# A change to a kernel

A Trainium2 kernel in raw Bass. Each change is traced through the code before it is run; then its result is given, and at the end why.

## The inputs

From the reference program:

~~~python
D_MODEL = 1024
BATCH = 1
SEQ = 256
DEPTH = 4
HEAD_DIM = 128
N_HEADS = D_MODEL // HEAD_DIM
N_DIFF_HEADS = D_MODEL // (2 * HEAD_DIM)
D_FF = 2816
ROPE_THETA = 500000.0
ROT_DIM = HEAD_DIM // 4
Q_BLOCK = 128
N_MIXERS = 3
EPS = 1e-6
NEG = -1e30
SB_NEG = -1e4
N_SB = (DEPTH + 2) // 3
N_DIFF = (DEPTH + 1) // 3
N_FOX = DEPTH // 3
kernel_name = "hybrid_sb_diff_fox_macaron"
F32 = jnp.float32
_drawn_inputs = setup_inputs
def setup_inputs(seed: int = 0) -> dict:
    key = jax.random.key(seed)
    ks = jax.random.split(key, 13)
    D, F = D_MODEL, D_FF
    x = jax.random.normal(ks[0], (BATCH, SEQ, D), F32)
    norm_g = 1.0 + 0.02 * jax.random.normal(ks[1], (DEPTH, 3, D), F32)
    final_g = 1.0 + 0.02 * jax.random.normal(ks[2], (D,), F32)
    ffn_w_gate = jax.random.normal(ks[3], (DEPTH, 2, D, F), F32) * D ** -0.5
    ffn_w_up = jax.random.normal(ks[4], (DEPTH, 2, D, F), F32) * D ** -0.5
    ffn_w_down = jax.random.normal(ks[5], (DEPTH, 2, F, D), F32) * F ** -0.5
    w_qkv = jax.random.normal(ks[6], (DEPTH, D, 3 * D), F32) * D ** -0.5
    w_o = jax.random.normal(ks[7], (DEPTH, D, D), F32) * D ** -0.5
    diff_lambda = 0.1 * jax.random.normal(ks[8], (N_DIFF, 4, HEAD_DIM), F32)
    diff_subln_g = 1.0 + 0.02 * jax.random.normal(ks[9], (N_DIFF, 2 * HEAD_DIM), F32)
    fox_w_f = jax.random.normal(ks[10], (N_FOX, D, N_HEADS), F32) * 0.5 * D ** -0.5
    fox_b_f = 2.0 + 0.1 * jax.random.normal(ks[11], (N_FOX, N_HEADS), F32)
    return {"x": x, "norm_g": norm_g, "final_g": final_g,
            "ffn_w_gate": ffn_w_gate, "ffn_w_up": ffn_w_up, "ffn_w_down": ffn_w_down,
            "w_qkv": w_qkv, "w_o": w_o,
            "diff_lambda": diff_lambda, "diff_subln_g": diff_subln_g,
            "fox_w_f": fox_w_f, "fox_b_f": fox_b_f}
def setup_inputs(seed=0):
    import zlib
    import numpy as np
    out = dict(_drawn_inputs(seed))
    spreads = {}
    factors = {'final_g': 7.805, 'diff_subln_g': 14.876, 'fox_b_f': 31.064, 'fox_w_f': 8.0}
    for name, (base, spread) in spreads.items():
        noise = np.random.default_rng([zlib.crc32(name.encode()), seed]).standard_normal(out[name].shape)
        drawn = base * np.exp(spread * noise) if base else spread * noise
        out[name] = __import__('jax').numpy.asarray(drawn.astype(out[name].dtype))
    for name, factor in factors.items():
        out[name] = (out[name] * factor).astype(out[name].dtype)
    return out
~~~

## The kernel

This version passes the check below. Parts that the changes do not touch are left out, as marked.

~~~python
import math
from contextlib import ExitStack
import numpy as np
import concourse.bass as bass
from concourse import mybir
F32 = mybir.dt.float32
F32R = mybir.dt.float32r
ALU = mybir.AluOpType
ACT = mybir.ActivationFunctionType
AX_X = mybir.AxisListType.X
P = 128
D, T, FF, DEPTH = 1024, 256, 2816, 4
HD = 128
DT = D // P
TB = T // P
COLS = 256
CHUNK = DT * COLS
HALF = CHUNK // 2
UNITS = FF // COLS
SEVEN = 2, 4, 7, 9
PLAIN = [s for s in range(UNITS) if s not in SEVEN and s - 1 not in SEVEN]
PAIRS = D // COLS
FFN_CHUNKS = 3 * UNITS + 3 * len(SEVEN)
ATT_CHUNKS = 4 * PAIRS
CHUNKS = DEPTH * (2 * FFN_CHUNKS + ATT_CHUNKS)
NORMS = 3 * DEPTH + 1
V_BANK = 2, 3, 2, 0
APART = 1, 2, 0, 3
BANKS = 4
HALF_D = D // 2
# ... lines 31 to 35 left out
RAW = 5
# ... lines 37 to 39 left out
EPS = 1e-6
# ... lines 41 to 43 left out
STICK, DIFF, FOX = range(3)
KINDS = [i % 3 for i in range(DEPTH)]
LAM_INIT = 0.8 - 0.6 * math.exp(-0.3 * KINDS.index(DIFF))
ROT = 32
# ... lines 48 to 51 left out
ATT_ORDER = ([("v", 0), ("v", 1), ("q", 0), ("k", 0), ("v", 2), ("v", 3), ("q", 1), ("k", 1)]
             + [x for j in range(2, PAIRS) for x in (("q", j), ("k", j), ("o", j - 2))]
             + [("o", PAIRS - 2), ("o", PAIRS - 1)])
FORMS = "t3", "t2", "t4"
PARTS = "b11", "t1", "t2", "b21", "t3", "t4", "b22"
def chained(s):
    return s in SEVEN and s - 2 in SEVEN
def pair_order(s):
# ... lines 60 to 72 stand in the diff
    order = []
    for s in range(UNITS):
        if s in SEVEN:
            order += pair_order(s)
        elif s - 1 in SEVEN:
            continue
        elif s - 2 in SEVEN:
            order += [("top", s), ("bottom", s), ("down", s - 2), ("down", s - 1)]
# ... lines 81 to 83 left out
FFN_ORDER = ffn_order()
def constants():
# ... lines 86 to 94 left out
    for at, mask in ((C_STRICT_T, strict), (C_CAUSAL, causal)):
        c[:, at:at + P] = mask
        c[:, at + 2 * P:at + 3 * P] = mask
    half = ROT // 2
    inv = np.float32(500000.0) ** (-np.arange(half, dtype=np.float32) * np.float32(2.0) / np.float32(ROT))
    ang = (np.arange(T, dtype=np.float32)[:, None] * inv[None, :].astype(np.float32)).astype(np.float64).T
    for at, f, sign in ((C_COS, np.cos, 1.0), (C_SIN, np.sin, -1.0)):
# ... lines 102 to 106 left out
    for layer in range(DEPTH):
        for part in range(3):
# ... lines 109 to 113 left out
SUMS, EXTRA = RAW, RAW + 1
def plan():
    uses, loads, users, places = [], [], [], {}
    for layer, n, c0, att, no in phases():
        order = ATT_ORDER if att else FFN_ORDER
        for w, (what, j) in enumerate(order, c0):
# ... lines 120 to 123 left out
            if (what, j) == ("b11", SEVEN[0]) and n == 0:
                loads.append(("b11", 0, 0, SEVEN[0], SUMS, None))
            if (what, j) == ("t1", SEVEN[0]) and n == 0:
                loads.append(("b22", 0, 0, SEVEN[0], EXTRA, None))
            if what == "t1":
                uses.append((what, no, j, SUMS, p + 1))
            elif what == "b22":
                uses.append((what, no, j, EXTRA, p + 1))
            elif what in FORMS:
# ... lines 133 to 138 stand in the diff
                loads.append((load, layer, n % 3, j, r % RAW, users[r - RAW] if r >= RAW else None))
                users.append(("form", len(FORMS) * (p + 1)) if load == "b11" else
                             ("lo", c0 + order.index(("t4", j)) + 1) if load == "b21" else
                             ("lo", c0 + order.index(("t3", j)) + 1) if load == "b12" else ("lo", w + 1))
# ... lines 143 to 154 stand in the diff
LAST_SUM = [c for c, use in enumerate(USES) if use[0] == "t1"][-1]
def trunk(nc, stream, x_in, gains, consts, lam_in, subln_in, wf_in, bf_in, final_in, out):
    with ExitStack() as ctx:
        def sb(name, shape, dt=F32):
            return ctx.enter_context(nc.sbuf_tensor(name, shape, dt))
        def sem(name):
            return ctx.enter_context(nc.semaphore(name))
# ... lines 162 to 168 left out
        final_gain = extra[:, 0, 0:D]
# ... lines 170 to 189 left out
        sums = sb("sums", [P, 2, TB])
        mean = sb("mean", [P, TB])
        r_col = sb("r_col", [P, TB])
# ... lines 193 to 213 left out
        acc = ctx.enter_context(nc.psum_tensor("acc", [P, 4, 512], F32))
# ... lines 215 to 222 left out
        acc_ready = sem("acc_ready")
        x_updated = sem("x_updated")
        turned_psum, turned_ready = sem("turned_psum"), sem("turned_ready")
        xg_hi_ready, xg_ready = sem("xg_hi_ready"), sem("xg_ready")
        squares_ready = sem("squares_ready")
# ... lines 228 to 232 left out
        minus_ready, r_neg_ready, final_loaded = sem("minus_ready"), sem("r_neg_ready"), sem("final_loaded")
        token_sums_ready, token_hi_ready, token_lo_ready = (
            sem("token_sums_ready"), sem("token_hi_ready"), sem("token_lo_ready"))
        part_psum, part_copied, pair_sums_ready = sem("part_psum"), sem("part_copied"), sem("pair_sums_ready")
        pair_silu_ready, pair_h_ready = sem("pair_silu_ready"), sem("pair_h_ready")
# ... lines 238 to 268 left out
        last_gained_ready, last_ready = sem("last_gained_ready"), sem("last_ready")
# ... lines 270 to 280 left out
        squares = [wide_flat[:, (BANKS + i) * HALF_D:(BANKS + i + 1) * HALF_D] for i in range(2)]
        attn = work[:, 2:4, 0:TRI]
        last_gained = wide_flat[:, 0:HALF_D]
# ... lines 284 to 293 left out
        both = lambda a: a.unsqueeze(1).broadcast_to([a.shape[0], 2, a.shape[1]])
# ... lines 295 to 300 left out
        S1, S2, S3, S4 = 1, 0, 4, 2
        def token_hi(i):
            if i in (S1, S2):
                at = 0 if i == S1 else 2
                return scratch_r[:, at:at + 2, 2 * T:2 * TRI]
            at = 5 if i == S3 else 3
            return wide_r[:, at * HALF_D:(at + 1) * HALF_D]
        def token_part(i, k):
            at = 0 if i == S1 else 2 if i == S2 else 5 if i == S3 else 3
# ... lines 310 to 316 left out
        def down(w, c):
            return w[:, c % RING, :].rearrange("p (k n) -> p k n", k=2)
        def x_part(bank):
            return x[:, bank % TB, bank // TB * HALF_D:(bank // TB + 1) * HALF_D]
# ... lines 321 to 326 left out
        def banks_of(n):
            return (0, 2, 1, 3) if n == NORMS - 1 else (0, 1, 2, 3)
# ... lines 329 to 364 left out
        block = ctx.enter_context(nc.Block())
# ... lines 366 to 428 left out
        def _(act):
# ... lines 430 to 452 left out
            def split_to(c):
                while split[0] <= min(c, CHUNKS - 1):
                    hi(split[0])
                    split[0] += 1
            def ffn(layer, n, c0, _, f):
# ... lines 458 to 463 left out
                def token_sums_hi(parts):
                    for i in parts:
                        which = (S3, S1, S2, S4)[i]
                        act.wait_ge(token_sums_ready, BANKS * f + i + 1)
                        source = halves(token_sum(which)) if which in (S1, S2) else token_sum(which)
                        nc.scalar.activation(token_hi(which), source, ACT.Copy).then_inc(token_hi_ready, 1)
                def silu(s, tb):
                    act.wait_ge(gu_psum, (f * len(PLAIN) + PLAIN.index(s)) * TB + tb + 1)
                    nc.scalar.activation(hidden_source(s)[tb], unit_bank(s, tb)[:, 0:COLS], ACT.Silu,
                                         scale=r_col[:, tb:tb + 1]).then_inc(silu_ready, 1)
                def plain_step(s):
# ... lines 475 to 492 left out
                    q = c0 + FFN_ORDER.index(("b11", s + 1))
# ... lines 494 to 497 left out
                def pair_step(s):
                    p, q = f * len(SEVEN) + SEVEN.index(s), c0 + FFN_ORDER.index(("b11", s))
# ... lines 500 to 506 stand in the diff
                        act.wait_ge(part_psum, len(PARTS) * p + part_count(s, "t1"))
                        nc.scalar.activation(fifth_copy(s), work[:, 3, :], ACT.Copy).then_inc(part_copied, 1)
                    def sixth_copied():
                        act.wait_ge(part_psum, len(PARTS) * p + part_count(s, "t2"))
                        nc.scalar.activation(first_sum, work[:, chain_bank(s), :], ACT.Copy).then_inc(part_copied, 1)
                    def silu_11():
                        act.wait_ge(part_psum, len(PARTS) * p + part_count(s, "b21"))
                        nc.scalar.activation(first_part[:, 0:COLS], work[:, seed_bank(s), 0:COLS], ACT.Silu,
                                             scale=r_col[:, 0:1]).then_inc(pair_silu_ready, 1)
                    def silu_21():
                        act.wait_ge(part_psum, len(PARTS) * p + part_count(s, "t4"))
                        nc.scalar.activation(pair_h[:], work[:, chain_bank(s), 0:COLS], ACT.Silu,
                                             scale=r_col[:, 1:2]).then_inc(pair_silu_ready, 1)
                    def silu_12():
                        act.wait_ge(r_neg_ready, f + 1)
                        act.wait_ge(pair_sums_ready, 2 * p + sum_count("c12"))
                        nc.scalar.activation(first_sum[:, 0:COLS], first_sum[:, 0:COLS], ACT.Silu,
                                             scale=r_neg[:, 0:1]).then_inc(pair_silu_ready, 1)
                    def silu_22():
                        act.wait_ge(r_neg_ready, f + 1)
                        act.wait_ge(pair_sums_ready, 2 * p + sum_count("c22"))
                        place = fifth_copy(s)[:, 0:COLS]
                        nc.scalar.activation(place, place, ACT.Silu, scale=r_neg[:, 1:2]).then_inc(pair_silu_ready, 1)
# ... lines 530 to 553 left out
                    if s > SEVEN[0]:
                        split_to(q + 6)
                    sixth_copied()
                    split_to(q + 7)
# ... lines 558 to 567 stand in the diff
                    elif s in SEVEN:
                        pair_step(s)
                split_to(c0 + FFN_CHUNKS + 3)
            def attention(layer, n, c0, _, kind):
                first = layer * PAIRS
                kind = KINDS[layer]
                def values(j):
                    split_to(c0 + ATT_ORDER.index(("v", j)) + 3)
                    act.wait_ge(v_psum, first + j + 1)
                    if j == 0:
                        act.wait_ge(r_col_ready, n + 1)
                    half, tb = j // TB, j % TB
                    nc.scalar.activation(v[:, tb, half * HALF_D:(half + 1) * HALF_D], work[:, V_BANK[j], :],
                                         ACT.Identity, scale=r_col[:, tb:tb + 1]).then_inc(v_ready, 1)
# ... lines 582 to 594 left out
                if kind == FOX:
# ... lines 596 to 598 left out
                    nc.scalar.activation(fg[:, 1], fg[:, 1], ACT.Exp, scale=-1.0).then_inc(act_step, 1)
# ... lines 600 to 619 left out
                def mix(b):
# ... lines 621 to 626 left out
                    if b == first + PAIRS - 1:
# ... lines 628 to 632 left out
                        nc.scalar.activation(scratch[:, 2, 0:2 * T], work[:, 0, :], ACT.Square).then_inc(osq_ready, 1)
                        return
                    nc.scalar.activation(head_out, work[:, 0, :], ACT.Copy)
                    nc.scalar.activation(scratch[:, 2, 0:2 * T], work[:, 0, :], ACT.Square).then_inc(osq_ready, 1)
                def sub_norm(b):
                    act.wait_ge(ovar_ready, b - first + 1)
                    nc.scalar.activation(scratch[:, 2, 0:T], scratch[:, 2, 0:T], ACT.Ln).then_inc(act_step, 1)
                    own_step()
                    nc.scalar.activation(scratch[:, 2, 0:T], scratch[:, 2, 0:T], ACT.Exp, scale=-0.5).then_inc(or_ready, 1)
                def sub_norm_split(b):
                    slot = 2 * (b % 2)
                    act.wait_ge(on_ready, b - first + 1)
# ... lines 645 to 648 left out
                def exponentials(a):
                    act.wait_ge(scores_ready, a + 1)
                    if kind == STICK:
                        nc.scalar.activation(s_b, s_a, ACT.Abs).then_inc(act_step, 1)
                        own_step()
                        nc.scalar.activation(s_b, s_b, ACT.Exp, scale=-1.0).then_inc(act_step, 1)
                        own_step()
                        nc.scalar.activation(s_c, s_b, ACT.Ln, bias=1.0).then_inc(exp_ready, 1)
                        act.wait_ge(stick_ready, KINDS[:layer].count(STICK) * PAIRS + a - first + 1)
                        nc.scalar.activation(s_c_hi, s_c, ACT.Copy).then_inc(stick_hi_ready, 1)
                    else:
                        for h in range(2):
                            for tb, cols in enumerate(ROWS):
                                ins = nc.scalar.activation(s_b[:, h, cols], s_a[:, h, cols], ACT.Exp,
                                                           bias=neg_max[:, h, tb:tb + 1],
                                                           accum_out=row_sum[:, h, tb:tb + 1])
                        ins.then_inc(exp_ready, 1)
                for j in range(PAIRS + 1):
                    a, b = first + j, first + j - 1
                    if j < PAIRS:
                        q_chunk = c0 + ATT_ORDER.index(("q", j))
                        split_to(q_chunk + 4)
                    elif kind != DIFF:
# ... lines 672 to 677 stand in the diff
                        mix(b)
                    if 0 < j < PAIRS and kind == DIFF:
                        sub_norm(b)
# ... lines 681 to 683 left out
                split_to(c0 + ATT_CHUNKS + (2 if kind == DIFF else 3))
            def seed_acc(n):
                for bank in range(BANKS):
                    act.wait_ge(turned_ready, BANKS * n + bank + 1)
                    if n:
                        act.wait_ge(x_updated, BANKS * n)
                    else:
                        act.wait_ge(x_loaded[bank // TB], 16)
                    nc.scalar.activation(acc[:, bank, :], x_part(bank), ACT.Identity, scale=2.0).then_inc(acc_seeded, 1)
            def update(n, i):
                bank = banks_of(n)[i]
                act.wait_ge(acc_ready, BANKS * (n - 1) + i + 1)
                nc.scalar.activation(x_part(bank), acc[:, bank, :], ACT.Identity, scale=0.5).then_inc(x_updated, 1)
            def square_sum(n, i):
                bank = banks_of(n)[i]
                if n:
                    act.wait_ge(x_updated, BANKS * (n - 1) + i + 1)
# ... lines 701 to 706 stand in the diff
                nc.scalar.activation(xg_part(xg_hi, bank), turned_gained(bank), ACT.Copy).then_inc(xg_hi_ready, 1)
            def next_input(n):
                if n == 0:
# ... lines 710 to 738 left out
                elif n < NORMS - 1:
# ... lines 740 to 746 left out
                    update(n, 3)
                    square_sum(n, 2)
                    square_sum(n, 3)
                    gained_hi(n, 2)
                    if n % 3 == 0:
                        split_to(split[0])
# ... lines 753 to 760 stand in the diff
                                         scale=r_col[:, 1:2]).then_inc(last_ready, 1)
            act.dma_start(cst[:, C_IDENT:C_LATER], consts[:, C_IDENT:C_LATER]).then_inc(ident_loaded, 16)
            for half in range(2):
                part = slice(half * HALF, (half + 1) * HALF)
                act.dma_start(raw[:, 0, part], stream[0, :, part]).then_inc(raw_loaded[0] if half else raw_half_loaded, 16)
# ... lines 766 to 772 left out
        def _(dve):
# ... lines 774 to 779 left out
            def lo(c):
# ... lines 781 to 784 left out
            def form(what, q):
                no, j = USES[q][1:3]
                p = no * len(SEVEN) + SEVEN.index(j)
                at = {part: q + i for i, (part, _) in enumerate(pair_order(j))}
                t2, t3, t4, b22 = (raw_at(USES[at[part]][3]) for part in ("t2", "t3", "t4", "b22"))
                if what == "t3":
                    dve.wait_ge(raw_loaded[USES[at["t3"]][3]], 16 * USES[at["t3"]][4])
                    dve.wait_ge(b22_loaded, 16 * (p + 1))
                    ins = nc.vector.tensor_tensor(t3, b22, t3, ALU.add)
                elif what == "t2":
                    dve.wait_ge(form_ready, len(FORMS) * p + 1)
                    dve.wait_ge(lo_ready, at["b11"] + 1)
                    ins = nc.vector.tensor_tensor(t2, t3, t2, ALU.add)
                else:
                    dve.wait_ge(form_ready, len(FORMS) * p + 2)
                    dve.wait_ge(lo_ready, at["b21"] + 1)
# ... lines 801 to 812 left out
            def split_to(c):
                while split[0] <= min(c, CHUNKS - 1):
                    lo(split[0])
                    split[0] += 1
# ... lines 817 to 829 left out
            def ffn(layer, n, c0, _, f):
                def hidden_lo(s):
                    u = f * UNITS + s
                    dve.wait_ge(h_hi_ready, u + 1)
                    nc.vector.tensor_tensor(m_lo[:, u % 2 * 2:u % 2 * 2 + 2, :], halves(hidden_bank(s)),
                                            m_hi[:, u % 2 * 2:u % 2 * 2 + 2, :].bitcast(F32),
                                            ALU.subtract).then_inc(h_split, 1)
# ... lines 837 to 839 left out
                def late_token_sums():
                    dve.wait_ge(token_sums_ready, BANKS * f + 2)
                    nc.vector.scalar_tensor_tensor(out=token_sum(S2), in0=token_sum(S1), scalar=-1.0, in1=token_sum(0),
                                                   op0=ALU.mult, op1=ALU.subtract).then_inc(token_sums_ready, 1)
                    dve.wait_ge(token_sums_ready, BANKS * f + 3)
                    nc.vector.scalar_tensor_tensor(out=token_sum(S4), in0=token_sum(2), scalar=-1.0, in1=token_sum(S2),
                                                   op0=ALU.mult, op1=ALU.subtract).then_inc(token_sums_ready, 1)
# ... lines 847 to 853 left out
                def token_sums_lo(parts):
                    for i in parts:
                        which = (S3, S1, S2, S4)[i]
                        dve.wait_ge(token_hi_ready, BANKS * f + i + 1)
                        value, low, high = token_sum(which), wide_r[:, which * HALF_D:(which + 1) * HALF_D], token_hi(which)
                        if which in (S1, S2):
                            value, low = halves(value), halves(low)
                        nc.vector.tensor_tensor(low, value, high.bitcast(F32), ALU.subtract).then_inc(token_lo_ready, 1)
                def gated(s, tb):
                    dve.wait_ge(silu_ready, (f * len(PLAIN) + PLAIN.index(s)) * TB + tb + 1)
                    nc.vector.scalar_tensor_tensor(out=hidden_source(s)[tb], in0=unit_bank(s, tb)[:, COLS:2 * COLS],
                                                   scalar=r_col[:, tb:tb + 1], in1=hidden_source(s)[tb], op0=ALU.mult,
                                                   op1=ALU.mult).then_inc(h_ready, 1)
                def plain_step(s):
                    if s == 0:
# ... lines 869 to 881 left out
                        gated(0, 1)
                        late_token_sums()
# ... lines 884 to 890 stand in the diff
                    else:
                        split_to(q - 1)
# ... lines 893 to 898 stand in the diff
                    gated(s, 0)
                    gated(s, 1)
                    split_to(q + 3)
                    if s > 1:
                        form("t4", q)
# ... lines 904 to 908 left out
                def pair_steps(s):
                    p, q = f * len(SEVEN) + SEVEN.index(s), c0 + FFN_ORDER.index(("b11", s))
                    def sum_12():
                        dve.wait_ge(part_copied, 3 * p + 3)
                        dve.wait_ge(part_psum, len(PARTS) * p + part_count(s, "b22"))
                        nc.vector.tensor_tensor(first_sum, work[:, 3, :], first_sum, ALU.add).then_inc(pair_sums_ready, 1)
                    def sum_22():
                        dve.wait_ge(part_copied, 3 * p + 2)
                        dve.wait_ge(part_psum, len(PARTS) * p + part_count(s, "t3"))
# ... lines 918 to 939 stand in the diff
                                                       op1=ALU.mult).then_inc(pair_h_ready, 1)
# ... lines 941 to 962 stand in the diff
                        split_to(q + 4)
                        hidden_lo(s - 1)
                        gate_11()
                        form("t4", q)
                        split_to(q + 8)
                        sum_22()
                        sum_12()
# ... lines 970 to 986 left out
            def attention(layer, n, c0, _, kind):
                kind = KINDS[layer]
                first = layer * PAIRS
# ... lines 990 to 997 left out
                if layer == 0:
                    lp = lam_q[:].rearrange("p (a b) -> p a b", b=2)
                    nc.vector.tensor_tensor(lam_p[:], lp[:, :, 0], lp[:, :, 1], ALU.mult).then_inc(lam_in_ready, 1)
# ... lines 1001 to 1079 left out
                def apart_mean():
                    dve.wait_ge(ovar_psum, PAIRS)
                    nc.vector.tensor_scalar(mean_apart[:], work[:, 3, 0:TB], 1.0 / COLS, EPS, ALU.mult,
                                            ALU.add).then_inc(ovar_ready, 1)
# ... lines 1084 to 1127 left out
                for j in range(PAIRS + 1):
# ... lines 1129 to 1152 left out
                    if j == PAIRS and kind != DIFF:
                        split_to(c0 + ATT_CHUNKS + 1)
                    if j and kind != DIFF:
# ... lines 1156 to 1165 stand in the diff
                        if j < PAIRS - 1:
                            split_to(q_chunk + (5 if j == 1 else 4))
                        sub_norm(b)
# ... lines 1169 to 1183 left out
            def early_update(i):
# ... lines 1185 to 1188 left out
                nc.vector.tensor_tensor(x_part(i), acc[:, i, :], x_part(i), ALU.add).then_inc(x_early, 1)
            def update(n, i):
                bank = banks_of(n)[i]
                dve.wait_ge(acc_ready, BANKS * (n - 1) + i + 1)
                if n == 3 * KINDS.index(DIFF) + 2:
                    dve.wait_ge(r_apart_ready, 1)
                    dve.wait_ge(x_early, i + 1)
                    nc.vector.scalar_tensor_tensor(out=x_part(bank), in0=work[:, APART[i], :],
                                                   scalar=r_apart[:, bank % TB:bank % TB + 1], in1=x_part(bank),
                                                   op0=ALU.mult, op1=ALU.add).then_inc(x_updated, 1)
                    return
                nc.vector.scalar_tensor_tensor(out=x_part(bank), in0=acc[:, bank, :], scalar=1.0, in1=x_part(bank),
                                               op0=ALU.mult, op1=ALU.add).then_inc(x_updated, 1)
            def gained(n, bank):
                by_row = gain[:, n, bank // TB * FIRST_KS:(bank // TB + 1) * FIRST_KS]
                dve.wait_ge(turned_psum, BANKS * n + bank + 1)
# ... lines 1205 to 1211 left out
            def next_input(n):
# ... lines 1213 to 1257 left out
                    gained(n, 3)
                    gained_lo(n, 3)
# ... lines 1260 to 1285 stand in the diff
                (attention if phase[3] else ffn)(*phase)
                next_input(phase[1] + 1)
        @block.tensor
        def _(pe):
# ... lines 1290 to 1313 left out
            def contract_last(c, slot, n, seeded=False):
                for i, bank in enumerate(banks_of(n)):
                    contract_bank(c, slot, bank, False, True, seeded=seeded).then_inc(acc_ready, 1)
                    if 0 < i < BANKS - 1 and n < NORMS - 1:
                        turn_part(n, i - 1)
            def turn_part(n, bank):
                if n:
                    pe.wait_ge(x_updated, BANKS * (n - 1) + bank + 1)
# ... lines 1322 to 1331 left out
            def ffn(layer, n, c0, _, f):
# ... lines 1333 to 1385 left out
                def first_step(u):
                    turn_part(n, 2)
                    pe.wait_ge(lo_ready, c0 + 1)
                    pe.wait_ge(xg_ready, BANKS * n + 1)
                    gate_up(u, 0, c0, top)
                    turn_part(n, 3)
                    pe.wait_ge(xg_ready, BANKS * n + 2)
                    gate_up(u, 1, c0, top).then_inc(top_used, 1)
                def quarter(bank, part, c, first, last):
                    pe.wait_ge(lo_ready, c + 1)
                    for k in range(FIRST_KS):
                        a_hi, a_lo = part(k)
                        ins = product(work[:, bank, :], a_hi, a_lo, wide_chunk(w_hi, c)[:, k, :], wide_chunk(w_lo, c)[:, k, :],
                                      start=first and k == 0, stop=last and k == FIRST_KS - 1, skip=True)
                    ins.then_inc(part_psum, 1)
                def pair_step(s):
                    p, q = f * len(SEVEN) + SEVEN.index(s), c0 + FFN_ORDER.index(("b11", s))
                    block_of = lambda tb, half: lambda k: tuple(
                        w[:, half * FIRST_KS + k, tb * P:(tb + 1) * P] for w in (xg_hi, xg_lo))
                    sum_of = lambda i: lambda k: token_part(i, k)
# ... lines 1406 to 1412 stand in the diff
                        quarter(3, sum_of(S1), at["t1"], True, False)
                        pe.wait_ge(part_copied, 3 * p + 1)
                        quarter(seed, block_of(0, 1), at["b21"], False, True)
# ... lines 1416 to 1418 left out
                        quarter(chain, sum_of(S2), at["t2"], False, False)
# ... lines 1420 to 1427 left out
                        pe.wait_ge(pair_sums_ready, 2 * p + sum_count("c22"))
# ... lines 1429 to 1438 left out
                    quarter(chain, block_of(0, 0), at["b11"], True, False)
                    hidden(s - 1)
                    if s == SEVEN[0]:
                        pe.wait_ge(token_lo_ready, BANKS * f + 3)
                    quarter(3, sum_of(S1), at["t1"], True, False)
                    pe.wait_ge(part_copied, 3 * p + 1)
                    quarter(chain, sum_of(S2), at["t2"], False, False)
# ... lines 1446 to 1463 stand in the diff
                            ins = nc.tensor.transpose(hidden_bank(s)[:, t * T + tb * P:t * T + (tb + 1) * P],
                                                      h[:, t * P:(t + 1) * P], ident)
                    ins.then_inc(h_psum, 1)
                def plain_step(s):
                    c = c0 + FFN_ORDER.index(("top", s))
                    after = s - 2 in SEVEN
# ... lines 1470 to 1472 left out
                    if s == 0:
                        first_step(s)
# ... lines 1475 to 1483 stand in the diff
                        gate_up(s, 0, c, top)
                        gate_up(s, 1, c, top).then_inc(top_used, 1)
# ... lines 1486 to 1488 left out
                    for tb in range(TB):
                        if s == 0:
                            pe.wait_ge(xg_ready, BANKS * n + 3 + tb)
# ... lines 1492 to 1506 left out
                def unit_down(s, banks=(0, 1, 2, 3)):
# ... lines 1508 to 1510 left out
                    if s == 0:
                        pe.wait_ge(acc_seeded, BANKS * (f + 1))
# ... lines 1513 to 1524 left out
            def attention(layer, n, c0, _, kind):
                kind = KINDS[layer]
                first = layer * PAIRS
# ... lines 1528 to 1530 left out
                def values(js):
                    half = js[0] // 2
# ... lines 1533 to 1562 left out
                def forget_sums():
                    pe.wait_ge(logits_copied, 1)
                    for tb in range(TB):
                        for i in range(2):
                            at = i * T + tb * P
# ... lines 1568 to 1646 left out
                def apart_squares():
                    pe.wait_ge(osq_ready, PAIRS)
                    for tb in range(TB):
                        for h in range(2):
                            at = h * T + tb * P
# ... lines 1652 to 1741 left out
def kernel(x, norm_g, final_g, ffn_w_gate, ffn_w_up, ffn_w_down, w_qkv, w_o,
# ... lines 1743 to 1751 left out
    half = lambda i: slice(i * HALF_D, (i + 1) * HALF_D)
    quarter = lambda w, i: wide_rows(w[half(i % 2), half(i // 2)])
    both = lambda a, b, i, u: wide_rows(np.concatenate([w[half(i), u * COLS:(u + 1) * COLS] for w in (a, b)], 1))
    chunks = []
    for what, layer, part, j, _, _ in LOADS:
# ... lines 1757 to 1790 left out
~~~

## The check

Each version is built for the chip and then run in the instruction-level simulator with its race detector on. The run must end, and the outputs must be finite and agree with the reference within bounds. A version can fail by a data race, a semaphore race, a deadlock, NaN or inf, wrong values, a read of memory that it has not written, or a refusal by the build. The simulator fills memory that was never written with NaN and refuses most reads of bytes that still belong to an earlier tile.

## Change 1, to the kernel above

~~~diff
--- before.py
+++ after.py
@@ -60,13 +60,13 @@
     if chained(s):
         return [("b11", s), ("t1", s), ("b21", s), ("down", s - 2), ("t2", s), ("b22", s), ("t3", s),
                 ("down", s - 1), ("t4", s)]
-    return [("b11", s), ("t1", s), ("t2", s), ("b21", s), ("t3", s), ("down", s - 1), ("t4", s), ("b22", s)]
+    return [("b11", s), ("t1", s), ("t2", s), ("b21", s), ("t3", s), ("b22", s), ("down", s - 1), ("t4", s)]
 def following(s):
     return SEVEN[SEVEN.index(s) + 1]
 def part_count(s, what):
     return [part for part, unit in pair_order(s) if unit == s].index(what) + 1
-def block_count(s, which):
-    return (("c11", "c22", "c12", "c21") if chained(s) else ("c11", "c22", "c21", "c12")).index(which) + 1
+def block_count(which):
+    return ("c11", "c22", "c12", "c21").index(which) + 1
 def sum_count(which):
     return ("c22", "c12").index(which) + 1
 def ffn_order():
@@ -133,6 +133,10 @@
                 uses.append((what, no, j, *places[{"t2": "b11", "t3": "b12", "t4": "b21"}[what]]))
             else:
                 uses.append((what, no, j, len(users) % RAW, len(users) // RAW + 1))
+            if what == "t4" and j in SEVEN[:-1] and not chained(following(j)):
+                loads.append(("b22", layer, n % 3, following(j), EXTRA, ("lo", c0 + order.index(("b22", j)) + 1)))
+            if what == "b21" and chained(j):
+                loads.append(("b22", layer, n % 3, j, EXTRA, ("lo", c0 + order.index(("b22", j - 2)) + 1)))
             for load in ("b12",) if what == "t1" else () if what in (*FORMS, "b22") else (what,):
                 r = len(users)
                 places[load] = r % RAW, r // RAW + 1
@@ -143,12 +147,8 @@
             if n % 3 and layer < DEPTH - 1 and what == "down" and j in (UNITS - 3, UNITS - 2):
                 load, place, last = ("b11", SUMS, "t1") if j == UNITS - 3 else ("b22", EXTRA, "b22")
                 loads.append((load, layer + 1, 0, SEVEN[0], place, ("lo", c0 + order.index((last, SEVEN[-1])) + 1)))
-            if what == "down" and chained(j + 2):
-                loads.append(("b22", layer, n % 3, j + 2, EXTRA, ("lo", c0 + order.index(("b22", j)) + 1)))
             if what == "down" and j + 1 in SEVEN[:-1]:
                 loads.append(("b11", layer, n % 3, following(j + 1), SUMS, ("lo", c0 + order.index(("t1", j + 1)) + 1)))
-            if what == "t4" and j in SEVEN[:-1] and not chained(following(j)):
-                loads.append(("b22", layer, n % 3, following(j), EXTRA, ("lo", c0 + order.index(("b22", j)) + 1)))
     return uses, loads
 USES, LOADS = plan()
 ADD_FROM = [i for i, load in enumerate(LOADS) if load[0] == "b12"]
@@ -500,7 +500,7 @@
                     def seeded():
                         act.wait_ge(part_psum, len(PARTS) * p + part_count(s, "b11"))
                         if chained(s):
-                            act.wait_ge(pair_h_ready, 4 * (p - 1) + block_count(s - 2, "c21"))
+                            act.wait_ge(pair_h_ready, 4 * (p - 1) + block_count("c21"))
                         nc.scalar.activation(work[:, seed_bank(s), :], work[:, chain_bank(s), :],
                                              ACT.Copy).then_inc(part_copied, 1)
                     def fifth_copied():
@@ -558,10 +558,11 @@
                     silu_11()
                     split_to(q + 8)
                     silu_22()
+                    split_to(q + 9)
+                    silu_12()
                     split_to(q + 10)
                     silu_21()
                     split_to(q + 11)
-                    silu_12()
                 for s in range(UNITS):
                     if s in PLAIN:
                         plain_step(s)
@@ -672,6 +673,8 @@
                         split_to(c0 + ATT_CHUNKS + 1)
                     if j:
                         weights(b)
+                    if j == PAIRS and kind == DIFF:
+                        split_to(c0 + ATT_CHUNKS + 1)
                     if j < PAIRS:
                         split_to(q_chunk + (5 if j else 6))
                     if j:
@@ -701,6 +704,12 @@
                 if n or i >= 2:
                     act.wait_ge(squares_ready, BANKS * n + i - 1)
                 nc.scalar.activation(squares[i % 2], x_part(bank), ACT.Square, scale=D ** -0.5,
+                                     accum_out=sums[:, bank // TB, bank % TB:bank % TB + 1]).then_inc(squares_ready, 1)
+            def last_square_sum(i):
+                n, bank = NORMS - 1, banks_of(NORMS - 1)[i]
+                act.wait_ge(acc_ready, BANKS * (n - 1) + i + 1)
+                act.wait_ge(squares_ready, BANKS * n + i - 1)
+                nc.scalar.activation(squares[i % 2], acc[:, bank, :], ACT.Square, scale=D ** -0.5,
                                      accum_out=sums[:, bank // TB, bank % TB:bank % TB + 1]).then_inc(squares_ready, 1)
             def gained_hi(n, bank):
                 act.wait_ge(turned_ready, BANKS * n + bank + 1)
@@ -753,8 +762,7 @@
                     gained_hi(n, 3)
                 else:
                     for i in range(BANKS):
-                        update(n, i)
-                        square_sum(n, i)
+                        last_square_sum(i)
                     act.wait_ge(last_gained_ready, 1)
                     act.wait_ge(r_col_ready, NORMS + 1)
                     nc.scalar.activation(last_gained, last_gained, ACT.Identity,
@@ -884,7 +892,9 @@
                         split_to(c0 + 5)
                         return
                     q = c0 + FFN_ORDER.index(("b11", s + 1))
-                    if s == 1:
+                    if s == 1 and n:
+                        token_sums_lo((0, 1, 2))
+                    elif s == 1:
                         token_sums_lo((0, 1))
                         hidden_lo(0)
                         token_sums_lo((2,))
@@ -893,6 +903,8 @@
                         hidden_lo(s - 2)
                         hidden_lo(s - 1)
                     form("t3", q)
+                    if s == 1 and n:
+                        hidden_lo(0)
                     split_to(q)
                     form("t2", q)
                     split_to(q + (1 if n else 0))
@@ -918,22 +930,22 @@
                         place = fifth_copy(s)
                         nc.vector.tensor_tensor(place, work[:, chain_bank(s), :], place, ALU.add).then_inc(pair_sums_ready, 1)
                     def gate_11():
-                        dve.wait_ge(pair_silu_ready, 4 * p + block_count(s, "c11"))
+                        dve.wait_ge(pair_silu_ready, 4 * p + block_count("c11"))
                         nc.vector.scalar_tensor_tensor(out=first_part[:, 0:COLS], in0=work[:, seed_bank(s), COLS:2 * COLS],
                                                        scalar=r_col[:, 0:1], in1=first_part[:, 0:COLS], op0=ALU.mult,
                                                        op1=ALU.mult).then_inc(pair_h_ready, 1)
                     def gate_21():
-                        dve.wait_ge(pair_silu_ready, 4 * p + block_count(s, "c21"))
+                        dve.wait_ge(pair_silu_ready, 4 * p + block_count("c21"))
                         nc.vector.scalar_tensor_tensor(out=pair_h[:], in0=work[:, chain_bank(s), COLS:2 * COLS],
                                                        scalar=r_col[:, 1:2], in1=pair_h[:], op0=ALU.mult,
                                                        op1=ALU.mult).then_inc(pair_h_ready, 1)
                     def gate_12():
-                        dve.wait_ge(pair_silu_ready, 4 * p + block_count(s, "c12"))
+                        dve.wait_ge(pair_silu_ready, 4 * p + block_count("c12"))
                         nc.vector.scalar_tensor_tensor(out=first_sum[:, 0:COLS], in0=first_sum[:, COLS:2 * COLS],
                                                        scalar=r_neg[:, 0:1], in1=first_sum[:, 0:COLS], op0=ALU.mult,
                                                        op1=ALU.mult).then_inc(pair_h_ready, 1)
                     def gate_22():
-                        dve.wait_ge(pair_silu_ready, 4 * p + block_count(s, "c22"))
+                        dve.wait_ge(pair_silu_ready, 4 * p + block_count("c22"))
                         place = fifth_copy(s)
                         nc.vector.scalar_tensor_tensor(out=place[:, 0:COLS], in0=place[:, COLS:2 * COLS],
                                                        scalar=r_neg[:, 1:2], in1=place[:, 0:COLS], op0=ALU.mult,
@@ -941,22 +953,19 @@
                     def first_of_chain():
                         if s == SEVEN[0]:
                             hidden_lo(s - 1)
-                        split_to(q + 5)
-                        if s == SEVEN[0]:
                             token_sums_lo((3,))
                         split_to(q + 6)
                         gate_11()
                         sum_22()
                         split_to(q + 7)
+                        sum_12()
                         split_to(q + 8)
                         gate_22()
-                        split_to(q + 9)
+                        gate_12()
+                        split_to(q + 10)
+                        gate_21()
                         form("t3", q + 8)
-                        gate_21()
-                        sum_12()
-                        split_to(q + 10)
                         form("t2", q + 8)
-                        gate_12()
                         hidden_lo(s)
                         split_to(q + 11)
                     def second_of_chain():
@@ -1156,10 +1165,10 @@
                         mix(b)
                     if j == PAIRS and kind == DIFF:
                         apart_split(b)
+                        split_to(c0 + ATT_CHUNKS + 1)
+                        apart_mean()
                         for i in range(BANKS - 1):
                             early_update(i)
-                        apart_mean()
-                        split_to(c0 + ATT_CHUNKS + 1)
                         dve.wait_ge(r_apart_ready, 1)
                     elif j and kind == DIFF:
                         sub_norm_mean(b)
@@ -1260,26 +1269,26 @@
                 else:
                     final_mean(0)
                     final_output(0, 0)
+                    final_mean(1)
                     final_gained()
-                    final_mean(1)
                     final_output(0, 1)
                     final_output(1, 0)
             def final_mean(tb):
                 dve.wait_ge(squares_ready, BANKS * (NORMS - 1) + 2 * tb + 2)
-                nc.vector.scalar_tensor_tensor(out=mean[:, tb:tb + 1], in0=sums[:, 0, tb:tb + 1], scalar=EPS,
+                nc.vector.scalar_tensor_tensor(out=mean[:, tb:tb + 1], in0=sums[:, 0, tb:tb + 1], scalar=4 * EPS,
                                                in1=sums[:, 1, tb:tb + 1], op0=ALU.add,
                                                op1=ALU.add).then_inc(mean_ready, 1)
             def final_output(tb, half):
                 dve.wait_ge(r_col_ready, NORMS + tb)
                 dve.wait_ge(final_loaded, 16)
-                part = x_part(TB * half + tb)
-                nc.vector.scalar_tensor_tensor(out=part, in0=part, scalar=r_col[:, tb:tb + 1],
+                bank = TB * half + tb
+                nc.vector.scalar_tensor_tensor(out=x_part(bank), in0=acc[:, bank, :], scalar=r_col[:, tb:tb + 1],
                                                in1=final_gain[:, half * HALF_D:(half + 1) * HALF_D],
                                                op0=ALU.mult, op1=ALU.mult).then_inc(y_ready, 1)
             def final_gained():
-                dve.wait_ge(x_updated, BANKS * (NORMS - 1))
+                dve.wait_ge(squares_ready, BANKS * NORMS)
                 dve.wait_ge(final_loaded, 16)
-                nc.vector.tensor_tensor(last_gained, x_part(3), final_gain[:, HALF_D:], ALU.mult).then_inc(last_gained_ready, 1)
+                nc.vector.tensor_tensor(last_gained, acc[:, 3, :], final_gain[:, HALF_D:], ALU.mult).then_inc(last_gained_ready, 1)
             dve.wait_ge(gain_loaded, 16)
             next_input(0)
             for phase in phases():
@@ -1406,7 +1415,7 @@
                     chain, seed = chain_bank(s), seed_bank(s)
                     at = {part: q + i for i, (part, unit) in enumerate(pair_order(s)) if unit == s}
                     if chained(s):
-                        pe.wait_ge(pair_h_ready, 4 * (p - 1) + block_count(s - 2, "c11"))
+                        pe.wait_ge(pair_h_ready, 4 * (p - 1) + block_count("c11"))
                         quarter(chain, block_of(0, 0), at["b11"], True, False)
                         pair_hidden(s - 2)
                         pe.wait_ge(pair_sums_ready, 2 * (p - 1) + sum_count("c12"))
@@ -1446,18 +1455,18 @@
                     quarter(seed, block_of(0, 1), at["b21"], False, True)
                     pe.wait_ge(part_copied, 3 * p + 3)
                     quarter(chain, sum_of(S3), at["t3"], False, False)
+                    if s == SEVEN[0]:
+                        pe.wait_ge(token_lo_ready, BANKS * (f + 1))
+                    quarter(3, sum_of(S4), at["b22"], False, True)
                     unit_down(s - 1).then_inc(down_used, 1)
                     pe.wait_ge(pair_sums_ready, 2 * p + sum_count("c22"))
                     quarter(chain, block_of(1, 1), at["t4"], False, True)
-                    if s == SEVEN[0]:
-                        pe.wait_ge(token_lo_ready, BANKS * (f + 1))
-                    quarter(3, sum_of(S4), at["b22"], False, True)
                 def pair_hidden(s):
                     second = s - 1 in SEVEN
                     first = s - second
                     p = f * len(SEVEN) + SEVEN.index(first)
                     for block in ("c12", "c22") if second else ("c11", "c21"):
-                        pe.wait_ge(pair_h_ready, 4 * p + block_count(first, block))
+                        pe.wait_ge(pair_h_ready, 4 * p + block_count(block))
                     for t in range(2):
                         for tb in range(TB):
                             h = (first_sum, fifth_copy(first))[tb] if second else (first_part, pair_h)[tb]
@@ -1475,9 +1484,9 @@
                     elif after:
                         p = f * len(SEVEN) + SEVEN.index(s - 2)
                         pe.wait_ge(lo_ready, c + 1)
-                        pe.wait_ge(pair_h_ready, 4 * p + block_count(s - 2, "c11"))
+                        pe.wait_ge(pair_h_ready, 4 * p + block_count("c11"))
                         gate_up(s, 0, c, top)
-                        pe.wait_ge(pair_h_ready, 4 * p + block_count(s - 2, "c21"))
+                        pe.wait_ge(pair_h_ready, 4 * p + block_count("c21"))
                         gate_up(s, 1, c, top).then_inc(top_used, 1)
                     else:
                         pe.wait_ge(lo_ready, c + 1)
~~~

### Trace

**Step 1. Hunks in order.**
- `pair_order` (unchained s = 2, 7): b22 moves ahead of ("down", s-1) and t4.
- `block_count`: one order, c11 c22 c12 c21.
- `plan`: the two EXTRA loads of b22 are appended before the ring load of the same item.
- ACT `seeded` and several DVE and PE lines: the new `block_count` signature.
- ACT first pair: `silu_12` now precedes `silu_21`, with `split_to(q + 9)` ahead of it.
- ACT attention: an early `split_to(c0 + ATT_CHUNKS + 1)` for DIFF.
- ACT final norm: squares come from acc; `update` is gone.
- DVE `plain_step(1)` for n > 0: `hidden_lo(0)` falls behind form t3.
- DVE `first_of_chain`: `sum_12` and `gate_12` earlier, `gate_21` and the forms later.
- DVE DIFF tail: split and `apart_mean` before `early_update`.
- DVE final: 4·EPS, operands from acc, `final_mean(1)` before `final_gained`.
- PE `pair_step`: b22 before `unit_down` and t4.

**Step 2. Do the part counts match PE issue order?** For s = 2 the new list is b11 q, t1 q+1, t2 q+2, b21 q+3, t3 q+4, b22 q+5, down(1) q+6, t4 q+7. `part_count` skips the down, whose unit is s-1, so b22 = 6 and t4 = 7. PE issues b11, t1, t2, b21, t3, b22, down, t4. The two orders agree, and chunk indices come from `enumerate(pair_order(s))`.

**Step 3. PSUM bank 3.** b22 accumulates on t1 in bank 3 with first=False. Could it overwrite while ACT's `fifth_copied` still reads that bank? PE waits `part_copied, 3 * p + 3` before t3, and all three copies then lie behind it. No other printed quarter starts a group in bank 3 between t1 and b22. DVE's `sum_12` reads bank 3 only after part_psum reaches 7p+6. The next t1 there is the chained pair's, and PE first waits `pair_sums_ready, 2 * (p - 1) + sum_count("c12")`, which closes the reuse.

**Step 4. Counter orders.** pair_sums: DVE runs `sum_22` then `sum_12`, giving 2p+1 and 2p+2, as `sum_count` says. pair_silu: ACT runs silu_11, silu_22, silu_12, silu_21, giving 1 to 4. pair_h: DVE runs gate_11, gate_22, gate_12, gate_21, giving 1 to 4. For chained pairs the old list was already this one. `pair_hidden(2)` waits for c21 = 4, and `pair_hidden(3)` for c12 = 3 and c22 = 2. Each count covers the gate it names. Chained `seeded` waits 4(p-1)+4, so the last reader of the earlier chain bank, `gate_21`, is done.

**Step 5. A cycle in the first pair?** The definition of RING is left out, but outside DIFF ACT ends attention with `split_to(c0 + ATT_CHUNKS + 3)`. With RING 3 that would need the next FFN's first chunk consumed before its norm, so RING is at least 4.
- DVE: lo to q+6, gate_11 (silu_11 needs b21), sum_22 (needs t3), lo q+7, sum_12 (needs b22, which needs lo q+5).
- PE runs b22, then down(s-1), then t4. t4 needs lo q+7 and c22's sum, both available.
- ACT: hi q+8, silu_22, hi q+9, silu_12 (needs sum_12), hi q+10, silu_21 (needs t4). hi q+10 reuses at latest chunk q+6, the down, which PE passes without any later gate.
- DVE: lo q+8, gate_22, gate_12, lo q+10, gate_21. Only then does PE leave `pair_hidden(s)`, which precedes the chained t1 and b21. Nothing before gate_21 needs those.

No cycle appears.

**Step 6. Fourth token sum for s = 2.** PE's wait for token_lo 4(f+1) now stands before b22, ahead of the down and t4. DVE supplies it right after `hidden_lo(s - 1)`, before split q+6. Its token_hi comes from an ACT place left out. DVE's printed `split_to(q + 3)` has released b11 to b21, so with RING at least 4 ACT could split to q+6 meanwhile without needing lo q+4. The removed `split_to(q + 5)` is subsumed by q+6.

**Step 7. Raw slots.** The EXTRA load for a chained j is queued just before b21(j)'s ring load and waits lo of b22(j-2), chunk q+5. DVE reaches that in its first split, and form t3 of j-2 read EXTRA earlier on DVE. Ring order is b11, b12, b21, down, b11', b12', b21'. b21' waits lo t3 and b12' waits the three forms of p, all done before split q+10. So form t3' after q+10 can obtain b12' and b22'. The load for 7 at t4 of 4 keeps its place, because t4 adds no load. b22_loaded still counts 2, 4, 7, 9.

**Step 8. `plain_step(1)` with n > 0.** `token_sums_lo((0, 1, 2))` precedes `hidden_lo(0)`. If ACT splits hidden 0 before token sum 2, does it need DVE? The transposes depend on h_ready, which `gated(0, 1)` gave in step 0. form t3 waits on loads whose slots earlier work freed. Neither waits on `hidden_lo(0)` in a printed line.

**Step 9. DIFF tail.** ACT's early split reaches index 17, whose ring predecessor is at most index 13, ("o", 1). The j = 3 trip already split to 11+5 = 16. o1 belongs to trip 3 in ATT_ORDER, before trip 4's mix is needed; PE's lines there are left out. DVE's lo 17 waits on that ACT split, which precedes ACT's mix. `apart_mean` waits only ovar_psum; `early_update` writes x from acc and touches neither bank 3 nor mean_apart.

**Step 10. Final scaling.** acc was seeded with scale 2.0 and the old update took 0.5·acc, so acc = 2x. Squares give 4·mean, 4·EPS is added, and r is halved; acc·r·gain equals the former value. The remaining output, last_gained, uses acc bank 3 and the same r.

**Step 11. Final PSUM collisions.** The Trainium skill's PSUM page counts two engines reading one bank together as a collision. Bank order is 0, 2, 1, 3. final_output(0,0) reads bank 0 behind final_mean(0), which waits squares 50, covering banks 0 and 2. `final_mean(1)` waits 52, and bank 3, bank 2 and bank 1 reads follow on DVE after it. PE works on a later bank while ACT reads an earlier one, guarded by acc_ready per bank. DVE reads one PSUM operand per instruction, which is legal.

**Step 12. Dropped waits.** x_updated no longer rises at n = 12. Printed waiters go up to 4·11 for `turn_part` and seeds at n = 11; no printed line wants 48. For squares, i = 0 waits 47, which covers slot 0's last write (i = 2 of norm 11), and i = 1 waits 48. The wide regions under squares and last_gained are last read by PE before acc_ready. final_output overwrites x, whose last seed read lies behind acc_seeded, acc_ready and squares_ready. ACT waits last_gained, then r_col 14; DVE issues mean(1) first, so neither blocks the other.

**Step 13. Weighing.** No fault was established. The riskiest new access is DVE reading acc in `final_output` beside ACT's squares, closed by `dve.wait_ge(squares_ready, BANKS * (NORMS - 1) + 2 * tb + 2)` with the 52 wait in final_mean(1). Residual doubt sits in unseen ring and load waits. The forecast is a pass.

Verdict before the run: it passes the check (chance of passing: 85 in 100).

### Result

The version passed the check. It also gave the right result on a Trainium2 chip.

## Why change 1 passed

A near version failed with a data race:

~~~text
PsumBankConflict: PSUM bank conflict (core 0): DVE READ(acc) and the earlier Activation READ(acc) both use PSUM bank 3, partitions 0-31, and nothing orders them: the earlier instruction is Activation instruction #1127 and engine DVE is only synchronized with Activation instructions through #1125.
Prior Instruction I-3726 : ACT Activation wait:S[squares_ready]>=50 out=[dt.float32@wide_set+2560:[[3072, 128], [1, 512]], dt.float32@sums_set+3:[[4, 128], [1, 1]]] in=[dt.float32@acc_set+1536:[[2048, 128], [1, 512]], 0, 0.03125, 0] func=ActivationFunctionType.Square  update:S[squares_ready]++1
[cut]
~~~

From that version to this one (the hunks that bear on the fault; 5 others are left out):

~~~diff
--- before.py
+++ after.py
@@ -1265,6 +1270,6 @@
                     final_mean(0)
                     final_output(0, 0)
+                    final_mean(1)
                     final_gained()
-                    final_mean(1)
                     final_output(0, 1)
                     final_output(1, 0)
@@ -1282,5 +1287,5 @@
                                                op0=ALU.mult, op1=ALU.mult).then_inc(y_ready, 1)
             def final_gained():
-                dve.wait_ge(acc_ready, BANKS * (NORMS - 1))
+                dve.wait_ge(squares_ready, BANKS * NORMS)
                 dve.wait_ge(final_loaded, 16)
                 nc.vector.tensor_tensor(last_gained, acc[:, 3, :], final_gain[:, HALF_D:], ALU.mult).then_inc(last_gained_ready, 1)
~~~

The easiest place to break is the final norm, where DVE now reads acc while ACT squares the same banks. Here `final_mean(1)` comes before `final_gained`, and `final_gained` itself waits `dve.wait_ge(squares_ready, BANKS * NORMS)`, which is 4·13 = 52. The four last squares raise the count from 48 to 52, so DVE reads `acc[:, 3, :]` only after the square of bank 3 is complete.

The near version waited `acc_ready` at 4·12 = 48 instead. That orders DVE after TensorE's bank 3 result, not after ACT's read of it. Its `final_gained` also ran before `final_mean(1)`, so the latest squares wait was `final_mean(0)`'s 50, the squares of banks 0 and 2.

The message agrees. ACT #1127 waits 50, as i = 3 does (48 + 3 - 1), reads acc at offset 1536 (bank 3) and writes `sums_set+3`. DVE was ordered only through #1125, the i = 1 square by this count. The DVE instruction is not printed, so `final_gained` is the likely reader.

The deciding rule is the Trainium skill's, on its PSUM page: two engines in one bank and quadrant collide, a ScalarE read against a VectorE read included. The remaining reads of banks 2 and 1 follow `final_mean(1)` on DVE.

The trace in hindsight. The forecast was right. Step 11 decided it: `final_mean(1)` waits 52 before DVE reads banks 3, 2 and 1, and bank 0 is read behind 50. Step 13 names `final_output` as the riskiest read; the near version's race is at bank 3, likely `final_gained`, which the same 52 covers and which also has its own wait of 52.

Steps 5, 6, 8, 9 and 10 lean on left-out lines: the ring depth, the place of the token copies, ACT's split of hidden 0, PE's attention lines, and how `r_col` follows `mean`. The pass settles that this build ends with right values and no reported race. The chip run, reported separately, gave the right result.

To carry over. When a reader moves from an SBUF copy to PSUM, check that it waits for every other engine's access to that bank, reads included, and not only for the matmul that filled it.
